# A change to a kernel

A Trainium2 kernel in raw Bass. Each change is traced through the code before it is run; then its result is given, and at the end why.

## The inputs

From the reference program:

~~~python
D_MODEL = 1024
BATCH = 1
SEQ = 512
DEPTH = 2
N_A_LAYERS = DEPTH // 2
N_B_LAYERS = DEPTH - N_A_LAYERS
EPS = 1e-6
A_HEADS = 8
A_DK = 128
A_DV = 256
A_QK_W = A_HEADS * A_DK
A_V_W = A_HEADS * A_DV
A_CONV_CH = 2 * A_QK_W + A_V_W
A_IN_W = A_CONV_CH + A_V_W + 2 * A_HEADS
CONV_W = 4
CHUNK = 64
B_Q_HEADS = 32
B_KV_HEADS = 4
B_GROUP = B_Q_HEADS // B_KV_HEADS
B_HD = 64
B_W = B_Q_HEADS * B_HD
B_KV_W = B_KV_HEADS * B_HD
WINDOW = 128
BLOCK = 128
N_BUCKETS = 32
MAX_DIST = 128
N_MIXERS = 2
POOL_WINDOWS = (2, 4, 8, 16)
N_POOL_GROUPS = len(POOL_WINDOWS)
POOL_GROUP_DIM = D_MODEL // N_POOL_GROUPS
CONV_KERNEL = 31
D_FF = ((8 * D_MODEL // 3 + 255) // 256) * 256
RMS_EPS = 1e-6
LN_EPS = 1e-5
FFN_RESIDUAL_WEIGHT = 0.5
N_POOL_LAYERS = len(range(0, DEPTH, N_MIXERS))
N_CONV_LAYERS = len(range(1, DEPTH, N_MIXERS))
_drawn_inputs = setup_inputs
def setup_inputs(seed=0):
    out = dict(first_inputs(seed))
    for name, value in second_inputs(seed + 1).items():
        if name != "x":
            out[name + "_2"] = value
    return out
def setup_inputs(seed=0):
    import zlib
    import numpy as np
    out = dict(_drawn_inputs(seed))
    spreads = {}
    factors = {'a_norm': 2.756,
     'a_o_gain': 4.891,
     'kv_norm': 8.0,
     'k_gain': 8.0,
     'b_norm': 8.0,
     'b_q_gain': 8.0,
     'b_sinks': 64.0,
     'pool_b_2': 200.0,
     'conv_b_pw1_2': 200.0,
     'conv_b_dw_2': 200.0,
     'conv_ln_b_2': 200.0,
     'conv_b_pw2_2': 200.0,
     'norm_g_2': 8.0,
     'ffn_w_in_2': 4.272,
     'ffn_w_out_2': 4.262,
     'pool_w_2': 2.956,
     'pool_scale_2': 32.184,
     'conv_w_pw1_2': 35.339,
     'conv_w_dw_2': 35.662,
     'conv_ln_g_2': 64.0,
     'conv_w_pw2_2': 26.998}
    for name, (base, spread) in spreads.items():
        noise = np.random.default_rng([zlib.crc32(name.encode()), seed]).standard_normal(out[name].shape)
        drawn = base * np.exp(spread * noise) if base else spread * noise
        out[name] = __import__('jax').numpy.asarray(drawn.astype(out[name].dtype))
    for name, factor in factors.items():
        out[name] = (out[name] * factor).astype(out[name].dtype)
    return out
~~~

## The kernel

This version passes the check below. Parts that the changes do not touch are left out, as marked.

~~~python
import math
from contextlib import ExitStack
import numpy as np
import concourse.bass as bass
from concourse import mybir
F32 = mybir.dt.float32
F32R = mybir.dt.float32r
ACT = mybir.ActivationFunctionType
ALU = mybir.AluOpType
P = 128
D = 1024
T = 512
KC = D // P
TC = T // P
A_HEADS, A_DK, A_DV, TAPS = 8, 128, 256, 4
A_QK_W, A_V_W = A_HEADS * A_DK, A_HEADS * A_DV
A_Z0 = 2 * A_QK_W + A_V_W
A_AB0 = A_Z0 + A_V_W
A_PAIRS = A_HEADS // 2
B_HEADS, B_KV, B_HD = 32, 4, 64
B_W, B_KV_W = B_HEADS * B_HD, B_KV * B_HD
WINDOW = 128
BUCKETS, MAX_DIST = 32, 128
FF = 2816
FF_STEPS = FF // 256
DW = 31
DW_PAD = DW // 2
SHIFTS = 4
PE_STEPS = 5
PE_TAPS = SHIFTS * PE_STEPS
POOL_PAD = 8
LEVELS = 5
BK = 32
TILE = 2048
MASKED = -1e30
EPS, LN_EPS = 1e-6, 1e-5
# ... lines 37 to 43 stand in the diff
T_B = T_KV + 2
T_FF = [len(TILES)]
TILES += FF_TILES
T_POOL = len(TILES)
TILES += "P"
T_FF.append(len(TILES))
TILES += FF_TILES
T_FF.append(len(TILES))
TILES += FF_TILES
T_PW1 = len(TILES)
TILES += "I" * 8
T_PW2 = len(TILES)
TILES += "O" * 4
T_FF.append(len(TILES))
TILES += FF_TILES
CHUNKS = {"I": 2, "O": 8, "F": 8, "P": 8}
CHUNK_CREDIT, SPLIT_CREDIT, IN_CREDIT, OUT_CREDIT = 1, 2, 4, 8
def chunks_before(t):
    return sum(CHUNKS[k] for k in TILES[:t])
def in_before(t):
    return 2 * TILES[:t].count("I") + 8 * TILES[:t].count("F")
def out_before(t):
    return 8 * (TILES[:t].count("O") + TILES[:t].count("P"))
def pairs_before(t):
    return TILES[:t].count("O") + TILES[:t].count("F")
def at(f, t, i, period):
    return f(t) if i is None else i * (f(t + period) - f(t)) + f(t)
class Marks:
    def __init__(self, sem, names):
        self.sem, self.names = sem, names
        self.n, self.pos, self.next = len(names), {x: k for k, x in enumerate(names)}, 0
        assert len(self.pos) == self.n
    def begin(self, eng, done=0):
        if done < self.n:
            eng.sem_inc(self.sem, self.n - done)
        self.next = -done
    def done(self, name, ins):
        assert self.names[self.next % self.n] == name, (name, self.names[self.next % self.n])
        self.next += 1
        ins.then_inc(self.sem, 1)
    def wait(self, eng, name, i=0):
        eng.wait_ge(self.sem, i * self.n + (self.n + self.pos[name] + 1))
    def before(self, eng, name, i=0):
        eng.wait_ge(self.sem, i * self.n + (self.pos[name] + 1))
def bucket_runs():
# ... lines 89 to 110 left out
def build(nc, x, a_norm, a_w_in, a_conv, a_A_log, a_dt_bias, a_o_gain, a_w_out, kv_norm, w_kv,
# ... lines 112 to 115 left out
    with ctx:
# ... lines 117 to 120 left out
        xT = sb("xT", [P, KC, T])
# ... lines 122 to 229 left out
        ps = ctx.enter_context(nc.psum_tensor("ps", [P, 8, T], F32))
# ... lines 231 to 233 left out
        chunk_done = sem("chunk_done")
        in_free = sem("in_free")
# ... lines 236 to 276 left out
        def round_tile(act, t, i=None, period=0):
            act.wait_ge(raw_loaded[t % 2], at(lambda u: 16 * (u // 2 + 1), t, i, period))
            if t >= 2 or i is not None:
                act.wait_ge(chunk_done, at(lambda u: chunks_before(u - 1) + CHUNK_CREDIT, t, i, period))
            nc.scalar.activation(w_hi[:, t % 2], w_raw[:, t % 2], ACT.Copy).then_inc(hi_done, 1)
        def split_tile(dve, t, i=None, period=0):
            dve.wait_ge(hi_done, at(lambda u: u + 1, t, i, period))
            nc.vector.tensor_tensor(w_lo[:, t % 2], w_raw[:, t % 2], w_hi[:, t % 2].bitcast(F32),
                                    ALU.subtract).then_inc(lo_done, 1)
        def arriving(pe, h_from, wh, wl, banks, read=None, behind={}):
            for k in range(KC):
                pe.wait_ge(h_ready, h_from + k + 1)
                for c in range(2):
# ... lines 290 to 295 left out
                    elif c == 1 and read is not None:
# ... lines 297 to 306 left out
        def pe_tile(pe, t, i=None, period=0, h_from=None, all_free=False, between=None, read=None, behind={}):
# ... lines 308 to 310 left out
            if kind == "I":
                bank = 2 * ((in_before(t) // 2) % 2)
                pe.wait_ge(in_free, at(in_before, t, i, period) + (IN_CREDIT if all_free else IN_CREDIT - 2))
# ... lines 314 to 334 left out
        def add_chunks(dve, t, ns, i=None, period=0, scale=1.0, bias=None, stat=None):
            for n in ns:
                dve.wait_ge(chunk_done, at(chunks_before, t, i, period) + (n + 1 + CHUNK_CREDIT))
                src = ps[:, 4 + n % 4]
                if bias is not None:
                    ins = nc.vector.scalar_tensor_tensor(xT[:, n], src, col(bias, n), xT[:, n], ALU.add, ALU.add)
                else:
                    ins = nc.vector.scalar_tensor_tensor(xT[:, n], src, scale, xT[:, n], ALU.mult, ALU.add)
                ins.then_inc(out_free, 1)
                if stat is not None and n >= 2:
                    dve_sum(dve, stat, n - 1)
        def wait_chunk(eng, t, c, i=None, period=0):
            eng.wait_ge(chunk_done, at(chunks_before, t, i, period) + (c + 1 + CHUNK_CREDIT))
        def out_added(eng, t, n):
            eng.wait_ge(out_free, out_before(t) + n + 1 + OUT_CREDIT)
        def in_all_free(eng, t, i=None, period=0):
            eng.wait_ge(in_free, at(in_before, t, i, period) + IN_CREDIT)
        def out_all_free(eng, t, i=None, period=0):
            eng.wait_ge(out_free, at(out_before, t, i, period) + OUT_CREDIT)
        def act_squares(act, m, ready, src=None):
            for n in range(KC):
# ... lines 356 to 358 left out
                elif m and n == 1:
                    act.wait_ge(stat_ready, m)
                elif m:
                    act.wait_ge(sum_ready, 7 * m)
                nc.scalar.activation(n_sq[:, n % 2], (xT if src is None else src)[:, n], ACT.Square).then_inc(sq_ready, 1)
        def pe_warm(n, bank):
            for _ in range(n):
                nc.tensor.matmul(ps[:, bank], ones[:], level_mask[:, 0:4], start=True, stop=True)
        def pe_sums(pe, m, t, bank=6, warm=0):
            pe_warm(warm, 0)
            out_all_free(pe, t)
# ... lines 370 to 384 left out
        def pe_stat(pe, m, t, warm=(0, 0, 0)):
            in_all_free(pe, t)
            pe_sums(pe, m, t, warm=warm[0])
            pe_warm(warm[1], 0)
            pe_spread(pe, m)
            pe_warm(warm[2], 0)
# ... lines 391 to 403 left out
        def dve_sum(dve, m, n):
# ... lines 405 to 407 left out
            nc.vector.tensor_tensor(n_sum[:], n_sq[:, 0] if n == 1 else n_sum[:], n_sq[:, n % 2],
                                    ALU.add).then_inc(sum_ready, 2 if n == 1 else 1)
# ... lines 410 to 424 left out
        def dve_rstd(dve, m, copied=False, meanwhile=None):
            dve.wait_ge(sq_ready, 8 * m + 8)
            dve.wait_ge(sum_ready, 7 * m + 7)
            nc.vector.tensor_tensor(n_sum[:], n_sum[:], n_sq[:, (KC - 1) % 2], ALU.add).then_inc(total_ready, 1)
# ... lines 429 to 435 left out
        def dve_h(dve, m, q, gain, prev_tile=None):
            rstd = n_rstd[:] if m in COPIED else ps[:, 7]
            for n in range(KC + 1):
                if n < KC:
# ... lines 440 to 446 left out
                    nc.vector.scalar_tensor_tensor(n_h[:, n % 2], xT[:, n], col(*gain(n)), rstd,
# ... lines 448 to 452 left out
        def act_h(act, q, after={}):
# ... lines 454 to 458 left out
        def act_gained(act, m, q, t, gain, last=None):
            for n in range(KC):
                out_added(act, t, n)
                nc.scalar.activation(h_hi[:, n], xT[:, n], ACT.Copy, scale=col(*gain(n))).then_inc(h_hi_ready, 1)
                if n == KC - 1 and last is not None and m != POOL_STAT:
                    round_tile(act, last)
# ... lines 465 to 468 left out
                nc.scalar.activation(n_sq[:, n % 2], xT[:, n], ACT.Square).then_inc(sq_ready, 1)
        def dve_gained(dve, q, gain, add):
            for n in range(KC + 1):
                if n < KC:
                    add(n)
                if n >= 1:
                    dve.wait_ge(h_hi_ready, 8 * q + n)
                    nc.vector.scalar_tensor_tensor(h_lo[:, n - 1], xT[:, n - 1], col(*gain(n - 1)),
                                                   h_hi[:, n - 1].bitcast(F32), ALU.mult, ALU.subtract
                                                   ).then_inc(h_ready, 1)
        def gp_sums(pool, m):
            pool.wait_ge(stat_ready, m)
            last = KC - 1 - len(SQUARES_LEFT.get(m, ()))
            for n in range(1, last + 1):
# ... lines 483 to 485 left out
                ins = nc.gpsimd.tensor_tensor(n_sum[:], n_sq[:, 0] if n == 1 else n_sum[:], n_sq[:, n % 2], ALU.add)
# ... lines 487 to 584 left out
        def dve_gates(dve):
# ... lines 586 to 591 left out
            gates_dve.done("z", v.tensor_tensor(g["t0"][:], abp[:, :, 8:16], wide(a_dt), ALU.add))
# ... lines 593 to 595 left out
            gates_dve.done("u", v.tensor_scalar(g["u"][:], g["t1"][:], 1.0, None, ALU.add))
            gates_dve.wait(dve, "u")
            gates_dve.done("um1", v.tensor_scalar(g["t0"][:], g["u"][:], -1.0, None, ALU.add))
# ... lines 599 to 605 left out
            gates_dve.done("l2", v.tensor_tensor(g["t1"][:], g["t1"][:], g["t2"][:], ALU.add))
            gates_dve.wait(dve, "l2")
            gates_dve.done("sp", v.tensor_tensor(g["t1"][:], g["t1"][:], g["t3"][:], ALU.add))
# ... lines 609 to 611 left out
        def dve_decays(dve):
# ... lines 613 to 618 left out
            gates_dve.done("neg", v.tensor_tensor(g["t3"][:], tot, g["neg_cum"][:], ALU.add))
# ... lines 620 to 625 left out
        def pe_filler(pe, tiles, i=None, period=0, h_from=None):
            def parts():
                for u in tiles:
                    pe.wait_ge(lo_done, at(lambda w: w + 1 + SPLIT_CREDIT, u, i, period))
                    wh, wl = w_hi[:, u % 2], w_lo[:, u % 2]
                    if h_from is not None and u == tiles[0]:
                        pe.wait_ge(in_free, in_before(u) + IN_CREDIT - 2)
                        arriving(pe, h_from, wh, wl, (0, 1))
                        for _ in range(2 * KC):
                            yield
                        continue
                    if TILES[u] == "F":
                        pe.wait_ge(pair_ready, pairs_before(u) + 1)
                        buf = pairs_before(u) % 2
                        for n in range(8):
                            pe.wait_ge(in_free, in_before(u) + (n - 1 + IN_CREDIT))
                            for k in range(2):
                                w, dst = slice(k * D + n * P, k * D + n * P + P), ps[:, n % 2]
                                nc.tensor.matmul(dst, wh[:, w], a_hi[:, buf, k], start=k == 0, stop=False)
                                nc.tensor.matmul(dst, wh[:, w], a_lo[:, buf, k], start=False, stop=False)
                                ins = nc.tensor.matmul(dst, wl[:, w], a_hi[:, buf, k], start=False, stop=k == 1)
                                if k == 1:
                                    ins.then_inc(chunk_done, 1)
                                yield
                        continue
                    for c in range(2):
                        pe.wait_ge(in_free, at(in_before, u, i, period) + (c - 1 + IN_CREDIT))
                        for k in range(KC):
                            w, dst = slice(k * 256 + c * P, k * 256 + c * P + P), ps[:, c]
                            nc.tensor.matmul(dst, wh[:, w], h_hi[:, k], start=k == 0, stop=False)
                            nc.tensor.matmul(dst, wh[:, w], h_lo[:, k], start=False, stop=False)
                            ins = nc.tensor.matmul(dst, wl[:, w], h_hi[:, k], start=False, stop=k == KC - 1)
                            if k == KC - 1:
                                ins.then_inc(chunk_done, 1)
                            yield
            left = parts()
            def emit(n=None):
                while n is None or n > 0:
                    if next(left, left) is left:
                        break
                    n = None if n is None else n - 1
            return emit
# ... lines 668 to 673 left out
        def pe_a_first(pe):
            n = pe_filler(pe, range(4), h_from=0)
# ... lines 676 to 680 left out
        def pe_a(pe, i):
# ... lines 682 to 685 left out
            fill = pe_filler(pe, range(k0, k0 + (4 if last_pair(i) else 6)), r, period)
            fill(20 if last_pair(i) else 4)
            out_all_free(pe, *a_tile_at(0, i))
# ... lines 689 to 810 left out
        def act_take_q(act, c, i):
            if isinstance(i, int) and i < 0:
# ... lines 813 to 818 left out
            elif not isinstance(i, int):
                n_dve.before(act, f"cv{c + 6}{TAPS - 1}", i)
            nc.scalar.activation(conv_in[:, c % 2, TAPS - 1:], ps[:, c % 2], ACT.Copy).then_inc(in_free, 1)
# ... lines 822 to 824 left out
        def act_a_first(act):
            n_act.begin(act, n_act.n)
            round_tile(act, 1)
            for c in (0, 1):
                act_take_q(act, c, -1)
            round_tile(act, 2)
# ... lines 831 to 833 left out
            round_tile(act, 3)
# ... lines 835 to 839 left out
            round_tile(act, 4)
# ... lines 841 to 844 left out
        def act_a(act, i):
            fn = nc.scalar.activation
            last, held = last_pair(i), held_pair(i)
            def take_z(c):
                t, r, period = a_tile_at(c // 2, i)
                wait_chunk(act, t, c % 2, r, period)
                fn(z_gate[:, c], ps[:, c % 2], ACT.Silu).then_inc(in_free, 1)
# ... lines 852 to 854 left out
            def rounded(k):
                if last:
                    k = {1: None, 2: 2, 3: 3, 4: None, 5: 4, 6: 5, 7: None}[k]
                    if k is not None:
                        round_tile(act, T_KV - 6 + k)
                elif held and k >= 6:
                    if k == 6:
                        round_tile(act, *a_tile_at(0, i + 1))
                else:
                    round_tile(act, *a_tile_at(k, i))
# ... lines 865 to 915 left out
            for c in range(TC):
# ... lines 917 to 923 left out
                elif c == 2:
# ... lines 925 to 957 left out
            if last:
                round_tile(act, T_KV)
            else:
                round_tile(act, *a_tile_at(1 if held else 0, i + 1))
# ... lines 962 to 967 left out
        def dve_tap(dve, c, j, i, n=None):
            v = nc.vector
            if j == 0:
# ... lines 971 to 974 left out
                dve.wait_ge(in_free, at(in_before, t, r, period) + (2 + IN_CREDIT))
            w = (0, 8)[c == 2] if c < 4 else 16 + c - 4
            step = 2 if c < 4 else 4
            for u in range(2):
# ... lines 979 to 984 left out
                else:
                    n_dve.wait(dve, f"cv{c + u}{j - 1}", i)
                    ins = v.scalar_tensor_tensor(dst, src, tap, dst, ALU.mult, ALU.add)
                n_dve.done(f"cv{c + u}{j}", ins)
        def dve_a_first(dve):
# ... lines 990 to 993 left out
            split_tile(dve, 1)
            dve.wait_ge(conv_pad, 1)
            convolved(0)
            split_tile(dve, 2)
            dve_gates(dve)
            convolved(2)
            split_tile(dve, 3)
# ... lines 1001 to 1003 left out
            split_tile(dve, 4)
            convolved(6)
        def dve_a(dve, i):
# ... lines 1007 to 1012 left out
            def split(k):
                if last:
                    k = {1: None, 2: 2, 3: 3, 4: None, 5: 4, 6: 5, 7: None}[k]
                    if k is not None:
                        split_tile(dve, T_KV - 6 + k)
                elif held and k >= 6:
                    if k == 6:
                        split_tile(dve, *a_tile_at(0, i + 1))
                else:
                    split_tile(dve, *a_tile_at(k, i))
            def held_adds(n):
                if last and n >= 0:
                    t = T_KV - 4 + n // 8
                    wait_chunk(dve, t, n % 8)
                    dve.wait_ge(in_free, in_before(t) + n % 8 + IN_CREDIT)
                    v.tensor_tensor(xT[:, n % 8], xT[:, n % 8], ps[:, n % 2], ALU.add).then_inc(in_free, 1)
# ... lines 1029 to 1071 left out
            for l in lv:
# ... lines 1073 to 1076 left out
                elif l == 2:
# ... lines 1078 to 1085 left out
                elif l == 2 and not last:
# ... lines 1087 to 1111 left out
            for c in range(TC - 1):
                for a in heads:
# ... lines 1114 to 1116 left out
                    else:
                        decayed = gate["last"][:, c, bass.ds(i * 2 + a, 1)]
                        ins = v.scalar_tensor_tensor(state[:, a], state[:, a], decayed, ps[:, 4 + a, A_DV:], ALU.mult, ALU.add)
# ... lines 1120 to 1126 left out
            for a in heads:
                t, r, period = a_tile_at(a, i)
                for d in range(2):
                    dve.wait_ge(in_free, at(in_before, t, r, period) + (d + 1 + IN_CREDIT))
# ... lines 1131 to 1153 left out
            if held:
                split_tile(dve, *a_tile_at(1, i + 1))
# ... lines 1156 to 1160 left out
            add_chunks(dve, t, range(0, 4), r, period)
            split(7)
            if last:
                add_chunks(dve, t, range(4, 8), r, period)
                split_tile(dve, T_KV)
                dve_gained(dve, 1, gain_of("kv_norm"), lambda n: add_chunks(dve, t + 1, (n,), r, period))
                return
            add_chunks(dve, t, (4,), r, period)
            dve_tap(dve, 6, 0, i)
            add_chunks(dve, t, (5,), r, period)
            dve_tap(dve, 6, 1, i)
            add_chunks(dve, t, (6, 7), r, period)
            dve_tap(dve, 6, 2, i)
            add_chunks(dve, t + 1, (0, 1), r, period)
            dve_tap(dve, 6, 3, i)
            add_chunks(dve, t + 1, (2, 3), r, period)
            split_tile(dve, 4 + NA, i, NA)
            add_chunks(dve, t + 1, range(4, 8), r, period)
        NB = 2 * len("IIO")
# ... lines 1180 to 1188 left out
        b_dve = Marks(sem("b_dve"), [f"{x}{pp}" for pp in range(2) for x in
                      [y for step in ("T0", "N0", "T1", "T2", "N1", "D1", "T3", "N2", "D2", "N3", "D3")
                         for y in {"T": [f"sk{step[1]}", f"add{step[1]}", f"top{step[1]}", f"neg{step[1]}", f"sd{step[1]}"],
# ... lines 1192 to 1197 left out
        def pe_kv(pe):
# ... lines 1199 to 1210 left out
            fill = pe_filler(pe, (T_B, T_B + 1), h_from=8 * 2)
# ... lines 1212 to 1244 left out
        def act_kv(act):
            fn = nc.scalar.activation
            round_tile(act, T_B)
            for c in range(2):
                act.wait_ge(in_free, in_before(T_KV) + c + 1 + IN_CREDIT)
# ... lines 1250 to 1254 left out
            round_tile(act, T_B + 1)
            q_act.begin(act, 6)
            b_act.begin(act, 2)
            in_all_free(act, T_B)
            for c in range(2):
                act_q_take(act, c, T_B, None, -1, 1)
            round_tile(act, T_B + 2)
# ... lines 1262 to 1272 left out
                act_z_take(act, c, T_B + 1, None, 1)
        def dve_kv(dve):
            v = nc.vector
            kv_dve.done("zeros", v.memset(head_ones[:], 0.0))
            kv_dve.wait(dve, "zeros")
            kv_dve.done("block0", v.memset(head_ones[0:B_HD, 0:B_HD], 1.0))
            kv_dve.done("block1", v.memset(head_ones[B_HD:P, B_HD:P], 1.0))
            split_tile(dve, T_KV + 1)
            dve_widen(dve, 1)
            dve_copied(dve, 1)
            def taken(c):
                wait_chunk(dve, T_KV + c // 2, c % 2)
                v.tensor_tensor(kvf[:, c], ps[:, c], n_rstd[:], ALU.mult).then_inc(in_free, 1)
            taken(0)
            taken(1)
            split_tile(dve, T_B)
            dve_h(dve, 1, 2, gain_of("b_norm"), prev_tile=T_KV + 1)
            kv_act.wait(dve, "root")
            kv_dve.done("rinv", v.reciprocal(tok[:, 0:16], tok[:, 0:16]))
            kv_dve.wait(dve, "rinv")
            for c in range(2):
                kv_dve.done(f"rw{c}", v.tensor_copy(
                    kv_sq[:, c].rearrange("p (n d) -> p n d", d=B_HD),
                    tok[:, 8 * c:8 * c + 8].rearrange("p (n o) -> p n o", o=1).to_broadcast([P, 8, B_HD])))
            split_tile(dve, T_B + 1)
            taken(2)
            taken(3)
            for c in range(2):
                kv_pe.wait(dve, f"rb{c}")
                kv_dve.done(f"n{c}", v.scalar_tensor_tensor(kvf[:, c], kvf[:, c], col("k_gain", 0), ps[:, 4 + c],
                                                            ALU.mult, ALU.mult))
            kv_pe.wait(dve, "kt")
            for u in range(2):
                kv_dve.done(f"kt{u}", v.tensor_copy(
                    k_tok[:, :, :, u, :].rearrange("p q j d -> p (q j) d"),
                    ps[:, 6:8].rearrange("p k t -> p (k t)").rearrange("p (n d) -> p n d", d=B_HD)))
            q_dve.begin(dve, 2)
            b_dve.begin(dve)
            split_tile(dve, T_B + 2)
            dve_q_scale(dve, -1, 1)
            kv_pe.wait(dve, "vr")
            kv_dve.done("vr", v.tensor_copy(v_rev[:].rearrange("p q j d -> p (q j d)"),
                                            ps[:, 6:8].rearrange("p k t -> p (k t)")))
        def width(b):
# ... lines 1317 to 1322 stand in the diff
            b_dve.wait(pe, f"add3{pp}", j)
            for c in range(2):
                q_act.wait(pe, f"sq{c}{pp}", j)
                q_pe.done(f"ss{c}{pp}", nc.tensor.matmul(ps[:, bank + c], head_ones[:], q_sq[:, c], start=True, stop=True))
        def pe_b(pe, j, pp):
            mm, tr = nc.tensor.matmul, nc.tensor.transpose
            m = lambda name, ins: b_pe.done(f"{name}{pp}", ins)
            last = last_step(j, pp)
            fill = (lambda n: None) if last else pe_filler(pe, (T_B + 2 + 3 * pp, T_B + 3 + 3 * pp), j, NB)
            def scores(b):
                if b == 0:
                    if pp:
                        q_dve.wait(pe, "nq10", j)
                    else:
                        q_dve.before(pe, "nq11", j)
                    b_act.before(pe, "vc1", j)
                else:
                    b_dve.wait(pe, f"add{b - 1}{pp}", j)
                for hh in range(4):
                    c, lo = hh // 2, B_HD * (hh % 2)
                    ins = mm(ps[:, 2 + hh % 2, c * 256:c * 256 + width(b)],
                             q_cur[lo:lo + B_HD, pp, c, b * P:b * P + P],
                             k_cur[lo:lo + B_HD, (3 - b) * P:(3 - b) * P + width(b)], start=True, stop=True)
                m(f"S{b}", ins)
            def turn(b):
                b_dve.wait(pe, f"pn{b}{pp}", j)
                if b:
                    b_act.wait(pe, f"pc{b - 1}{pp}", j)
# ... lines 1351 to 1357 stand in the diff
                for half in range(width(b) // P):
                    for hh in range(4):
                        ins = tr(ps[:, 4 + half, hh * P:hh * P + P], probs[:, b % 2, hh, half * P:half * P + P], ident[:])
                m(f"pt{b}", ins)
            def values(b):
                b_act.wait(pe, f"pc{b}{pp}", j)
                if b:
                    b_dve.wait(pe, f"pd{b}{pp}", j)
                n = width(b) // P
                for half in range(n):
                    for odd in range(2):
                        lo = B_HD * odd
                        ins = mm(ps[lo:lo + B_HD, 6 + b // 2, (b % 2) * 256:(b % 2) * 256 + 256], v_cur[:, b - half],
# ... lines 1371 to 1404 stand in the diff
            wait_chunk(act, t, c, i, NB)
            q_act.done(f"sq{c}{pp}", nc.scalar.activation(q_sq[:, c], ps[:, c], ACT.Square))
            nc.scalar.activation(q_cur[:, 1 - pp, c], ps[:, c], ACT.Copy).then_inc(in_free, 1)
        def act_z_take(act, c, t, i, pp):
            wait_chunk(act, t, c, i, NB)
            nc.scalar.activation(zb_gate[:, 1 - pp, c], ps[:, c], ACT.Silu).then_inc(in_free, 1)
        def act_q_root(act, j, pp, bank=2, meanwhile=None):
            for c in range(2):
                q_pe.wait(act, f"ss{c}{pp}", j)
                q_act.done(f"ln{c}{pp}", nc.scalar.activation(q_sq[:, c], ps[:, bank + c], ACT.Ln, bias=eps[:, 0:1], scale=1.0 / B_HD))
            if meanwhile is not None:
                meanwhile()
            for c in range(2):
                q_act.wait(act, f"ln{c}{pp}", j)
                q_act.done(f"rq{c}{pp}", nc.scalar.activation(q_sq[:, c], q_sq[:, c], ACT.Exp, scale=-0.5))
        def act_group(act, j):
            if not isinstance(j, int) or j:
                b_pe.wait(act, "pv31", j - 1)
            b_act.done("kc1", nc.scalar.activation(
                k_cur[:], k_rev[:, bass.ds(j, 1), :].rearrange("p o t -> p (o t)"), ACT.Copy))
            b_act.done("vc1", nc.scalar.activation(
                v_cur[:], v_rev[:, :, bass.ds(j, 1), :].rearrange("p q o d -> p q (o d)"), ACT.Copy))
        def act_b(act, j, pp):
            fn = nc.scalar.activation
            t = T_B + 2 + 3 * pp
            last = last_step(j, pp)
            m = lambda name, ins: b_act.done(f"{name}{pp}", ins)
            def exps(b):
                b_dve.wait(act, f"neg{b}{pp}", j)
                for hh in range(4):
                    p = probs[:, b % 2, hh, 0:width(b)]
                    ins = fn(p, p, ACT.Exp, bias=small["neg"][:, b % 2, hh:hh + 1], accum_out=small["sum"][:, b % 2, hh:hh + 1])
                m(f"ex{b}", ins)
                b_dve.wait(act, f"sd{b}{pp}", j)
                m(f"se{b}", fn(small["sinke"][:, b % 2], small["sinkd"][:, b % 2], ACT.Exp))
            def copy(b):
# ... lines 1441 to 1447 stand in the diff
            if not last:
                act_q_take(act, 0, t, j, j, pp)
            copy(1)
            exps(3)
            if not last:
                act_q_take(act, 1, t, j, j, pp)
            copy(2)
            if not last:
                round_tile(act, t + 2, j, NB)
            copy(3)
            def operand():
                for c in range(2):
                    b_dve.wait(act, f"gt{c}{pp}", j)
# ... lines 1461 to 1466 stand in the diff
                if pp == 1:
                    act_group(act, j + 1)
                act_z_take(act, 1, t + 1, j, pp)
                round_tile(act, t + 3, j, NB)
        def dve_q_scale(dve, j, pp):
            for c in range(2):
                q_act.wait(dve, f"rq{c}{pp}", j)
                q = q_cur[:, 1 - pp, c]
                q_dve.done(f"nq{c}{pp}", nc.vector.scalar_tensor_tensor(q, q, col("q_gain", 0), q_sq[:, c],
                                                                        ALU.mult, ALU.mult))
        def dve_b(dve, j, pp):
            v = nc.vector
            t = T_B + 2 + 3 * pp
            last = last_step(j, pp)
            m = lambda name, ins: b_dve.done(f"{name}{pp}", ins)
            own = lambda name: b_dve.wait(dve, f"{name}{pp}", j)
            sink = sinks[:, bass.ds(j * 8 + 4 * pp, 4)]
            def tops(b):
                b_pe.wait(dve, f"S{b}{pp}", j)
                if b == 0:
                    dve.wait_ge(bias_loaded[pp], j * 16 + 16)
                w, r = width(b), {k: x[:, b % 2] for k, x in small.items()}
                m(f"sk{b}", v.tensor_scalar(r["sink"], sink, 1.0, None, ALU.mult))
                for hh in range(4):
                    o = (hh // 2) * 256
                    ins = v.tensor_tensor_reduce(
                        out=probs[:, b % 2, hh, 0:w], in0=ps[:, 2 + hh % 2, o:o + w],
                        in1=bias_cur[:, pp, hh, 0:w], scale=1.0, scalar=-3.0e38, op0=ALU.add, op1=ALU.max,
                        accum_out=r["max"][:, hh:hh + 1])
                m(f"add{b}", ins)
                own(f"add{b}")
                m(f"top{b}", v.tensor_tensor(r["top"], r["max"], r["sink"], ALU.max))
                own(f"top{b}")
                m(f"neg{b}", v.tensor_scalar(r["neg"], r["top"], -1.0, None, ALU.mult))
                m(f"sd{b}", v.tensor_tensor(r["sinkd"], r["sink"], r["top"], ALU.subtract))
            def norms(b):
                w, r = width(b), {k: x[:, b % 2] for k, x in small.items()}
                b_act.wait(dve, f"se{b}{pp}", j)
                m(f"dn{b}", v.tensor_tensor(r["den"], r["sum"], r["sinke"], ALU.add))
                own(f"dn{b}")
                m(f"ri{b}", v.reciprocal(r["inv"], r["den"]))
                own(f"ri{b}")
                p = probs[:, b % 2, :, 0:w]
                m(f"pn{b}", v.tensor_tensor(p, p, r["inv"].rearrange("p (h o) -> p h o", o=1).to_broadcast([P, 4, w]),
                                            ALU.mult))
# ... lines 1512 to 1531 stand in the diff
                z = zb_gate[:, pp, c].rearrange("p (k b q) -> p k b q", k=2, b=2)
                m(f"gt{c}", v.tensor_tensor(z, z, o, ALU.mult))
            t_out, i = b_out_tile(j, pp)
            dve_pair(dve, t_out, zb_gate[:, pp], i, NB)
# ... lines 1536 to 1546 stand in the diff
            pe_tile(pe, t, h_from=8 * q, all_free=True)
            pe_sums(pe, m, t)
            pe_tile(pe, t + 1, between=lambda: pe_spread(pe, m))
            with pe.Fori(0, FF_STEPS // 2) as i:
                for r in range(2):
                    for k in range(3):
                        pe_tile(pe, t + 2 + 3 * r + k, i, 6)
            pe_tile(pe, t + 2 + 3 * (FF_STEPS - 1))
        def f_count(f, s, c, i=None):
            n = 2 * (FF_STEPS * f + s) + c + 1
            return n if i is None else i * 4 + n
        def ff_silu(act, t, c, i=None):
            act.wait_ge(in_free, at(in_before, t, i, 6) + (c + 1 + IN_CREDIT))
            nc.scalar.activation(f_gate[:, c], f_gate[:, c], ACT.Silu).then_inc(f_silu, 1)
        def gp_gated(pool, f, s, i=None):
            for c in range(2):
                pool.wait_ge(f_silu, f_count(f, s, c, i))
                nc.gpsimd.tensor_tensor(f_gate[:, c], f_gate[:, c], n_rstd[:], ALU.mult).then_inc(f_gated, 1)
        def gp_ff(pool, f):
            gp_gated(pool, f, 0)
            with pool.Fori(0, FF_STEPS // 2) as i:
                for r in range(2):
                    gp_gated(pool, f, 1 + r, i)
        def ff_round(act, f, t, i=None):
            for c in range(2):
                act.wait_ge(in_free, at(in_before, t, i, 6) + (c + 3 + IN_CREDIT))
                buf = a_buf(f, t)
                nc.scalar.activation(a_hi[:, buf, c], f_hid[:, c], ACT.Copy).then_inc(a_hi_ready, 1)
        def a_tile(f, t):
            s = (t - T_FF[f] + 1) // 3
            return T_FF[f] + 4 + 3 * s if s < FF_STEPS - 1 else T_FF[f] + 2 + 3 * (FF_STEPS - 1)
        def a_buf(f, t):
            return pairs_before(a_tile(f, t)) % 2
        def act_ff(act, f, m):
            t = T_FF[f]
            act_root(act, m)
            round_tile(act, t + 2)
            for c in range(2):
                ff_silu(act, t, c)
            ff_round(act, f, t)
            with act.Fori(0, FF_STEPS // 2) as i:
                for r in range(2):
                    u = t + 2 + 3 * r
                    round_tile(act, u + 1, i, 6)
                    ff_silu(act, u, 0, i)
                    round_tile(act, u + 2, i, 6)
                    ff_silu(act, u, 1, i)
                    round_tile(act, u + 3, i, 6)
                    ff_round(act, f, u, i)
            end = t + 2 + 3 * (FF_STEPS - 1)
            if end + 1 < len(TILES):
                round_tile(act, end + 1)
        def ff_scale(dve, t, c, i=None):
            wait_chunk(dve, t, c, i, 6)
            nc.vector.tensor_tensor(f_gate[:, c], ps[:, c], n_rstd[:], ALU.mult).then_inc(in_free, 1)
        def ff_product(dve, f, t, s, i=None):
            n = pairs_before(a_tile(f, t))
            dve.wait_ge(pair_ready, n if i is None else i * 2 + n)
            for c in range(2):
                wait_chunk(dve, t + 1, c, i, 6)
                dve.wait_ge(f_gated, f_count(f, s, c, i))
                nc.vector.tensor_tensor(f_hid[:, c], f_gate[:, c], ps[:, 2 + c], ALU.mult).then_inc(in_free, 1)
# ... lines 1609 to 1616 left out
        def dve_ff(dve, f, m, ending):
            t = T_FF[f]
            split_tile(dve, t + 1)
            dve_widen(dve, m)
            split_tile(dve, t + 2)
# ... lines 1622 to 1626 left out
            with dve.Fori(0, FF_STEPS // 2) as i:
                for r in range(2):
                    u = t + 2 + 3 * r
                    split_tile(dve, u + 1, i, 6)
                    ff_scale(dve, u, 0, i)
                    ff_scale(dve, u, 1, i)
                    split_tile(dve, u + 2, i, 6)
                    ff_product(dve, f, u, 1 + r, i)
                    add_chunks(dve, u + 2, range(0, 2), i, 6, scale=0.5)
                    split_tile(dve, u + 3, i, 6)
                    add_chunks(dve, u + 2, range(2, 4), i, 6, scale=0.5)
                    ff_pair(dve, f, u, i)
                    add_chunks(dve, u + 2, range(4, 8), i, 6, scale=0.5)
            ending(t + 2 + 3 * (FF_STEPS - 1))
        def dve_ff_next(dve, q, gain):
            def ending(end):
                split_tile(dve, end + 1)
                dve_gained(dve, q, gain, lambda n: add_chunks(dve, end, (n,), scale=0.5))
            return ending
        def dve_ff_stat(dve, m):
            def ending(end):
                add_chunks(dve, end, range(0, 8), scale=0.5, stat=m)
# ... lines 1649 to 1685 left out
        def pe_pool(pe, q):
# ... lines 1687 to 1713 left out
            in_all_free(pe, T_POOL)
            by_matrix(0)
            by_matrix(1)
            out_all_free(pe, T_POOL)
# ... lines 1718 to 1734 left out
        def act_pool(act, q):
            act_root(act, POOL_STAT, bank=4)
            for g in range(4):
                act_pool_out(act, g)
                if g == 2:
                    round_tile(act, T_POOL + 1)
        def dve_pool(dve, q, gain):
# ... lines 1742 to 1747 left out
            for n in range(KC):
                v.tensor_scalar(xT[:, n], xT[:, n], pool_bs[:, n:n + 1], None, ALU.add).then_inc(pool_biased, 1)
            def add(n):
                if n == 3:
                    split_tile(dve, T_POOL + 1)
                wait_chunk(dve, T_POOL, n)
                dve.wait_ge(pool_biased, n + 1)
                v.scalar_tensor_tensor(xT[:, n], ps[:, 4 + n % 4], col("pool_scale", n), xT[:, n], ALU.mult,
                                       ALU.add).then_inc(out_free, 1)
            dve_gained(dve, q, gain, add)
# ... lines 1758 to 1785 left out
        def pe_conv(pe, m, q):
# ... lines 1787 to 1789 left out
            with pe.Fori(0, KC // 2 - 1) as i:
                t = T_PW1 + NC
                pe_tile(pe, t, i, NC, between=lambda: pe.wait_ge(in_free, at(in_before, t, i, NC) + IN_CREDIT))
# ... lines 1793 to 1795 left out
            in_all_free(pe, T_PW2)
            for n in range(KC):
                if n in (KC - 4, KC - 3):
                    if n == KC - 4:
                        pe_warm(1, 2)
                    pe_taps(pe, n - (KC - 4))
                elif n == KC - 2:
                    pe_warm(1, 2)
# ... lines 1804 to 1814 left out
            pe_warm(6, 2)
# ... lines 1816 to 1864 left out
        def act_glu(act, base, i=None):
            t = T_PW1 + base
            if i is not None:
                round_tile(act, t + 1, i, NC)
            round_tile(act, t + 2, i, NC)
# ... lines 1870 to 1874 left out
        def act_conv(act, m):
# ... lines 1876 to 1879 left out
            for n in range(KC):
# ... lines 1881 to 1883 left out
                elif n < 2:
# ... lines 1885 to 1901 left out
            round_tile(act, T_PW2 + 1)
# ... lines 1903 to 1907 left out
            for s in (2, 3):
# ... lines 1909 to 1911 left out
                round_tile(act, T_PW2 + s)
            round_tile(act, T_PW2 + 4)
        def dve_glu(dve, base, i=None):
            v, t = nc.vector, T_PW1 + base
            for c in range(2):
# ... lines 1917 to 1923 left out
                v.tensor_tensor(own, ps[:, c:c + 1, :], rstd, ALU.mult).then_inc(in_free, 2)
                dve.wait_ge(glu_act, n + 1 if i is None else i * 2 + (n + 1))
                dve.wait_ge(in_free, at(in_before, t, i, NC) + (2 * c + 2 + IN_CREDIT))
                v.scalar_tensor_tensor(own, own, bias, glu_s[:, c:c + 1], ALU.add, ALU.mult).then_inc(glu_done, 1)
        def dve_taps(dve, i, taps):
            v = nc.vector
            dve.wait_ge(glu_done, 2 * i + 2)
            for j in taps:
                for c in range(2):
                    y, src = dw_y[:, 2 * i + c], glu[:, 2 * i + c, j:j + T]
                    tap = col("dw", j * KC + 2 * i + c)
                    if j == PE_TAPS:
                        ins = v.tensor_scalar(y, src, tap, col("dw_b", 2 * i + c), ALU.mult, ALU.add)
                    else:
                        dve.wait_ge(dw_step, i * DW_STEPS + 2 * (j - PE_TAPS) + c - 1)
                        ins = v.scalar_tensor_tensor(y, src, tap, y, ALU.mult, ALU.add)
                    ins.then_inc(dw_step, 1)
        def dve_taps_add(dve, i, c):
            dve.wait_ge(dw_step, i * DW_STEPS + DW_STEPS - 1 + c)
            dve.wait_ge(taps_done, 2 * i + c + 3)
            nc.vector.tensor_tensor(dw_y[:, 2 * i + c], dw_y[:, 2 * i + c], ps[:, 4 + c], ALU.add).then_inc(taps_added, 1)
        def dve_conv(dve, m):
# ... lines 1946 to 1949 left out
            split_tile(dve, T_PW1 + 1)
            dve_widen(dve, m - 1)
            split_tile(dve, T_PW1 + 2)
# ... lines 1953 to 1955 left out
            for i in range(KC // 2):
                t = T_PW1 + NC + 2 * i
                if i < KC // 2 - 1:
                    split_tile(dve, t + 1)
# ... lines 1960 to 1966 left out
                if i < KC // 2 - 1:
                    split_tile(dve, t + 2)
# ... lines 1969 to 1972 left out
            for n in range(KC):
                ln_dve.done(f"c{n}", v.scalar_tensor_tensor(dw_y[:, n], ps[:, 0], -1.0 / D, dw_y[:, n], ALU.mult, ALU.add))
            for n in range(2):
                dve.wait_ge(sq_ready, 8 * m + 2 * n + 6)
                ln_dve.done(f"p{n}", v.tensor_tensor(squares[2 * n], squares[2 * n], squares[2 * n + 1], ALU.add))
# ... lines 1978 to 1988 left out
            split_tile(dve, T_PW2 + 1)
            add_chunks(dve, T_PW2, (0, 1))
            scaled(5)
            dve_pair(dve, T_PW2 + 1, dw_y[:, 2:4])
            add_chunks(dve, T_PW2, (2, 3))
            scaled(6)
            scaled(7)
            for s in range(3):
                add_chunks(dve, T_PW2 + s, range(4 if s == 0 else 2, 8))
                if s < 2:
                    add_chunks(dve, T_PW2 + s + 1, range(0, 2))
                    dve_pair(dve, T_PW2 + s + 2, dw_y[:, 2 * s + 4:2 * s + 6])
                    split_tile(dve, T_PW2 + s + 2)
            split_tile(dve, T_FF[3])
            dve_gained(dve, 8, gain_of("norm_g", 5 * KC), lambda n: add_chunks(dve, T_PW2 + 3, (n,), bias="pw2_b"))
# ... lines 2004 to 2108 left out
        def gp_a(pool, i):
            mask4 = causal[:].rearrange("p (o q) -> p o q", o=1).to_broadcast([P, TC, P])
            pool.wait_ge(gate_loaded, i * 32 + 32)
            for a in heads:
                a_gp.done(f"msk{a}", nc.gpsimd.tensor_tensor(by_chunk(masked[:, a]), by_chunk(g_wide[:, a]), mask4, ALU.add))
# ... lines 2114 to 2123 left out
            for a in heads:
# ... lines 2125 to 2128 left out
                a_gp.done(f"osum{a}", nc.gpsimd.tensor_tensor(square[:, 2 * a], square[:, 2 * a], square[:, 2 * a + 1], ALU.add))
# ... lines 2130 to 2143 left out
        def act_setup(act):
            act.sem_inc(in_free, IN_CREDIT)
        wab_round, wab_ready = sem("wab_round"), sem("wab_ready")
        def dve_setup(dve):
# ... lines 2148 to 2150 left out
            for k in range(KC):
                dve.wait_ge(setup_pe, k + 1)
                v.tensor_copy(xT[:, k], ps[:, 2 + k % 6]).then_inc(x_ready, 1)
# ... lines 2154 to 2157 left out
        def dve_first_tile(dve):
            dve.wait_ge(wab_round, 1)
            nc.vector.tensor_tensor(wab_lo[:], wab_raw[:], wab_hi[:].bitcast(F32), ALU.subtract).then_inc(wab_ready, 1)
            split_tile(dve, 0)
# ... lines 2162 to 2174 left out
        def act_last(act, m, t):
            nc.scalar.activation(table_junk[:], eps[:, 0:1], ACT.Sqrt).then_inc(junk_ready, 1)
            for n in range(KC):
# ... lines 2178 to 2180 left out
                elif n == 1:
# ... lines 2182 to 2184 left out
                nc.scalar.activation(n_sq[:, n % 2], xT[:, n], ACT.Square).then_inc(sq_ready, 1)
                nc.scalar.activation(dw_y[:, n], xT[:, n], ACT.Copy, scale=col("final_g", n)).then_inc(y_gained, 1)
# ... lines 2187 to 2201 left out
        def pe_last(pe, m):
            def turned(q, ns):
                for n in ns:
# ... lines 2205 to 2207 left out
                if KC - 1 in ns:
                    ins.then_inc(y_pe, 1)
            in_all_free(pe, len(TILES))
# ... lines 2211 to 2225 left out
        T_A_END, T_B_END = T_KV, T_FF[0]
        def added(t):
            return lambda e, n: out_added(e, t, n)
        def end_of(f):
            return T_FF[f] + 2 + 3 * (FF_STEPS - 1)
# ... lines 2231 to 2234 left out
        def _(sp):
# ... lines 2236 to 2257 left out
            def b_step(j, pp):
                t = T_B + 2 + 3 * pp
                for k, c in enumerate((0, B_W)):
                    load(sp, t + k, cols256(b_w_in[0], bass.ds(j * 512 + (256 * (pp + 1) + c), 256)), j, NB)
                load(sp, t + 2, rows256(b_w_out[0], bass.ds(j * 512 + 256 * pp, 256)), j, NB)
# ... lines 2263 to 2266 left out
            load(sp, T_FF[0] - 1, rows256(b_w_out[0], slice(B_W - 256, B_W)))
            def ff(f):
                t, (l, k) = T_FF[f], FF_W[f]
# ... lines 2270 to 2327 left out
        def _(act):
# ... lines 2329 to 2333 left out
            round_tile(act, 0)
# ... lines 2335 to 2343 left out
            round_tile(act, T_KV + 1)
# ... lines 2345 to 2352 left out
            act_gained(act, 2, 3, T_B_END - 1, gain_of("norm_g", 0), last=T_FF[0] + 1)
# ... lines 2354 to 2356 left out
            act_gained(act, 4, 5, T_POOL, gain_of("norm_g", 2 * KC), last=T_FF[1] + 1)
            act_ff(act, 1, 4)
            act_gained(act, 5, 6, end_of(1), gain_of("norm_g", 3 * KC), last=T_FF[2] + 1)
# ... lines 2360 to 2364 left out
            act_gained(act, 8, 8, T_PW2 + 3, gain_of("norm_g", 5 * KC), last=T_FF[3] + 1)
# ... lines 2366 to 2446 left out
~~~

## The check

Each version is built for the chip and then run in the instruction-level simulator with its race detector on. The run must end, and the outputs must be finite and agree with the reference within bounds. A version can fail by a data race, a semaphore race, a deadlock, NaN or inf, wrong values, a read of memory that it has not written, or a refusal by the build. The simulator fills memory that was never written with NaN and refuses most reads of bytes that still belong to an earlier tile. The race detector takes semaphore waits and drains, with what follows from them, as order. Queue order serves between TensorE's matmuls and transposes, except in the row-tile case below; on another engine it does not order a compute instruction's write after an earlier compute instruction's read, whatever the distance. It also counts as data races, when nothing orders them, two engines on one PSUM bank and 32-partition quadrant, reads included; two matmuls from different row tiles of one tiling mode into one bank and quadrant; and two Pool instructions in which different Q7 cores both read or both write the same 16 partitions, the cores being counted from each operand's start partition. A wait on an engine's compute instruction covers its earlier compute instructions. Most reads of SBUF or PSUM bytes last written under another tensor's name are refused, padding included.

## Change 1, to the kernel above

~~~diff
--- before.py
+++ after.py
@@ -37,7 +37,7 @@
 A_BODY = "IIIIIIOO"
 A_TILES = "IIII" + A_BODY * (A_PAIRS - 2) + "IIIIII" + "IIFFOO"
 B_STEPS = B_HEADS // 4
-B_TILES = "II" + "IIO" * (B_STEPS - 1) + "O"
+B_TILES = "II" + "IIO" * (B_STEPS - 2) + "IIF" + "O"
 FF_TILES = "II" + "IIO" * (FF_STEPS - 1) + "O"
 TILES = A_TILES + "II" + B_TILES
 T_KV = len(A_TILES)
@@ -1317,6 +1317,8 @@
             return P if b == 0 else 2 * P
         def b_out_tile(j, pp):
             return (T_B + 4 + 3 * pp, j) if pp == 0 or not last_step(j, pp) else (T_FF[0] - 1, None)
+        def held_step(j, pp):
+            return isinstance(j, int) and 2 * j + pp == B_STEPS - 2
         def last_step(j, pp):
             return isinstance(j, int) and 2 * j + pp == B_STEPS - 1
         def pe_q_squares(pe, j, pp, bank=2):
@@ -1351,7 +1353,9 @@
                     if b > 1:
                         b_dve.wait(pe, f"pd{b - 1}{pp}", j)
                 else:
-                    if pp == 0:
+                    if last:
+                        out_all_free(pe, T_FF[0] - 2)
+                    elif pp == 0:
                         out_all_free(pe, T_B + 2, j, NB)
                     else:
                         out_all_free(pe, T_B + 2 + 3, j, NB)
@@ -1371,34 +1375,37 @@
                                  probs_T[:, b % 2, half, odd::2, :], start=half == 0, stop=half == n - 1)
                 m(f"pv{b}", ins)
             if last:
-                in_all_free(pe, T_FF[0])
-                fill = lambda n: pe_warm(1 if n else 0, 0)
+                fill = pe_filler(pe, (T_FF[0] - 2,))
             scores(0)
-            fill(4)
+            fill(1 if last else 4)
             scores(1)
-            fill(4)
+            fill(3 if last else 4)
             turn(0)
             scores(2)
-            fill(4)
+            fill(2 if last else 4)
             values(0)
+            fill(3 if last else 0)
             turn(1)
             scores(3)
-            fill(4)
+            fill(1 if last else 4)
             values(1)
+            fill(2 if last else 0)
             turn(2)
             if not last:
                 pe_q_squares(pe, j, pp)
-            fill(3)
+            fill(1 if last else 3)
             values(2)
-            fill(2)
+            fill(0 if last else 2)
             turn(3)
             fill(3)
             values(3)
             if last:
-                pe_warm(2, 0)
+                pe_warm(2, 2)
             else:
                 fill(8)
                 fill(0)
+            if held_step(j, pp):
+                return
             t, i = b_out_tile(j, pp)
             pe_tile(pe, t, i, NB)
         def act_q_take(act, c, t, i, j, pp):
@@ -1441,7 +1448,8 @@
                 b_pe.wait(act, f"pt{b}{pp}", j)
                 m(f"pc{b}", fn(probs_T[:, b % 2, 0].rearrange("p h q -> p (h q)"), ps[:, 4], ACT.Copy))
             exps(0)
-            round_tile(act, t + 1, j, NB)
+            if not last:
+                round_tile(act, t + 1, j, NB)
             exps(1)
             copy(0)
             exps(2)
@@ -1461,6 +1469,7 @@
                     fn(a_hi[:, pp, c], zb_gate[:, pp, c], ACT.Copy).then_inc(a_hi_ready, 1)
             if last:
                 operand()
+                round_tile(act, T_FF[0])
             else:
                 act_q_root(act, j, pp, meanwhile=operand)
                 act_z_take(act, 0, t + 1, j, pp)
@@ -1512,20 +1521,31 @@
             def copy(b):
                 b_pe.wait(dve, f"pt{b}{pp}", j)
                 m(f"pd{b}", v.tensor_copy(probs_T[:, b % 2, 1].rearrange("p h q -> p (h q)"), ps[:, 5]))
+            def held_add(*ns):
+                for n in ns if last else ():
+                    wait_chunk(dve, T_FF[0] - 2, n)
+                    v.tensor_tensor(xT[:, n], xT[:, n], ps[:, n % 2], ALU.add).then_inc(in_free, 1)
             tops(0)
             norms(0)
             tops(1)
-            split_tile(dve, t + 1, j, NB)
+            if not last:
+                split_tile(dve, t + 1, j, NB)
+            held_add(0, 1)
             tops(2)
             norms(1)
+            held_add(2)
             copy(1)
             tops(3)
+            held_add(3)
             norms(2)
+            held_add(4)
             copy(2)
             norms(3)
+            held_add(5)
             copy(3)
             if not last:
                 split_tile(dve, t + 2, j, NB)
+            held_add(6, 7)
             b_pe.wait(dve, f"pv3{pp}", j)
             for c in range(2):
                 o = ps[:, 6:8].rearrange("p k (b c q) -> p c k b q", b=2, c=2)[:, c]
@@ -1536,11 +1556,14 @@
             if not last:
                 dve_q_scale(dve, j, pp)
             if last:
+                split_tile(dve, T_FF[0])
                 dve_gained(dve, 3, gain_of("norm_g", 0), lambda n: add_chunks(dve, t_out, (n,), i, NB))
             else:
-                add_chunks(dve, t_out, range(0, 2), i, NB)
+                if not held_step(j, pp):
+                    add_chunks(dve, t_out, range(0, 2), i, NB)
                 split_tile(dve, t + 3, j, NB)
-                add_chunks(dve, t_out, range(2, 8), i, NB)
+                if not held_step(j, pp):
+                    add_chunks(dve, t_out, range(2, 8), i, NB)
         f_silu, f_gated = sem("f_silu"), sem("f_gated")
         def pe_ff(pe, f, m, q):
             t = T_FF[f]
~~~

### Trace

1. The diff, hunk by hunk.
 - `B_TILES`: the seventh "IIO" becomes "IIF", so tile T_B+22 (= T_FF[0]-2) changes kind; `in_before` and `out_before` shift after it.
 - `held_step`: true for static j=3, pp=0.
 - `turn(0)`: in the last step, `out_all_free(pe, T_FF[0] - 2)`.
 - `pe_b`, last step: `in_all_free` and bank-0 warm-ups go; a filler over tile T_FF[0]-2 arrives on banks 0/1; closing warm-ups go to bank 2; the held step skips `pe_tile`.
 - `act_b`: the rounding of T_FF[0] moves behind `operand()`.
 - `dve_b`: `held_add` (xT, banks 0/1, `in_free`); the split of T_FF[0] moves; the held step skips `add_chunks`.

2. Counters. B is now II, six IIO, IIF, O. Do the periodic forms `at(f, t, 3, 6)` still hold? `at` extrapolates from tiles T_B+2.., which are unchanged. For tiles up to T_B+22 every earlier tile is as before, so the result is exact. For T_B+23, extrapolation counts tile 22 as an O: chunks 8 (F also 8) and one pair (F also one) agree, while `in_before` and `out_before` would be 8 off. In step (3,0) tile T_B+23 appears only in `round_tile(act, t + 3, j, NB)` and `split_tile(dve, t + 3, j, NB)`, which use loads, chunks and hi counts. The old `out_all_free(pe, T_B + 2 + 3, j, NB)` would have been 8 high at j=3; the new `if last` branch replaces it with the direct count. The bank `2 * ((in_before(t) // 2) % 2)` gains 4 before the modulus, so it is unchanged.

3. Pair buffer. A has 4 + 4 pairs (two bodies "OO", then "FFOO"), so T_B+4 is pair 8 and tile 22 is pair 14: buf 0, which step pp=0 fills. The filler waits `pair_ready` for 15. The last O is pair 15, buf 1. The last step writes a_hi[:, 1], last read by tile T_B+19, whose chunks DVE added in step (2,1). The weight slice `k * D + n * P` fits the rows256 load made for that tile. The buffers agree.

4. Filler length. Tile F yields 8 × 2 = 16 times. The last-step fills are 1, 3, 2, 3, 1, 2, 1, 0, 3, sum 16. Cumulative 1, 4, 6, 9, 10, 12, 13, 13, 16: the final `chunk_done` increment is emitted.

5. Can `in_free` be met by a wrong increment? Let B = in_before(T_FF[0]-2). Chunk 0 waits B+3, chunk 1 waits B+4. The second z take of step (3,0), on ACT, is the one missing at B+3. If `held_add(0)` came first, chunk 1 could overwrite bank 1 unread. The A version has an extra `dve.wait_ge(in_free, ...)`; the new one does not. However `held_add(0, 1)` stands after `norms(0)`, whose `b_act.wait(dve, f"se0{pp}", j)` is on an ACT instruction of the last step, behind `act_z_take(act, 1, ...)`. A wait on an engine's compute instruction covers its earlier compute instructions, so the z take is complete before DVE's first increment. Every later increment of this stretch is DVE's alone, in order.

6. Banks 0/1. Chunk 2 waits B+5, i.e. held_add 0; chunk 7 waits B+10, i.e. held_add 5. Each add waits its own chunk, and ACT takes nothing from these banks in the last step. The next bank user, T_FF[0], enters with `all_free=True`, B+8+4, so all eight adds are over. Other matmuls between the halves of a chunk lie in banks 2 to 7; by the Trainium skill's page on PSUM, `first_mm` clears bits only in its own bank, so partial sums survive.

7. Deadlock, in PE order.
 - Chunks 0 and 1 need only step (3,0). Turn 0 needs pn0, scores(2) needs add1; both precede `held_add(0, 1)`.
 - Chunk 2 needs add 0. Chunk 3 needs add 1. Chunk 4 needs add 2, behind tops(2) (S2 issued) and norms(1) (se1, needing no later PE work; ACT's copy(0) follows pt0, issued).
 - Chunk 5 needs add 3, behind copy(1) (pt1 issued) and tops(3) (S3 issued); chunk 3 is complete.
 - Chunk 6 needs add 4, behind norms(2); chunk 4 completed at unit 10.
 - Chunk 7 needs add 5, behind copy(2) and norms(3); pt2 is issued and chunk 5 is complete.
 - Adds 6 and 7 follow copy(3), which needs pt3, issued before chunk 7. No cycle appears.

8. xT on DVE: does queue order have to carry add n to the later `add_chunks` of T_FF[0]-1? The Trainium skill's Vector engine page warns that the drain does not make same-engine read-after-write safe. Here ACT's `operand` waits gt, which covers the held adds; PE's last tile consumes that operand; and `add_chunks` waits its chunk. The earlier xT writes of step (2,1) are covered through ACT's waits on DVE marks in step (3,0) and DVE's waits back. Ordered.

9. Banks 4 to 7 without the O tile. Banks 4/5 were read by pc3 and pd3, waited in the previous `values(3)`. Banks 6/7 were read by gt of step (3,0), before `add0` of the last step, which PE waits before scores(1), ahead of values(0). `out_all_free` covers tile 19's adds. Warm-ups on bank 2: tops(3) was its last reader and turn(3) waits pn3 behind it.

10. Weight slots. Rounding T_FF[0] waits all chunks of tile 22, now emitted inside `pe_b`, so w_hi[:, 0] is free; the split follows hi_done. Rounds remain in order 22, 23, 24, 25 and splits likewise. SP's load of T_FF[0] depends on slot 0's earlier split, made in step (3,0). The PE tile T_FF[0]-1 needs lo_done for tile 23, split in step (3,0), so ACT's wait does not close a circle.

11. Removed waits. The dropped hi_done wait between tops(1) and tops(2): reuse of `small[..., 0]` is covered by se0, and of probs half 0 by S2, which follows pt0 on PE. Nothing rested on the split.

12. Operands: `held_add` takes xT and one PSUM source in fp32, legal for DVE. The driver loops and `dve_pair` are left out; `last_step` needs static j=3, consistent with `held_step`.

13. No fault stands. The riskiest access is PE's chunk 1 into bank 1, closed by the se0 wait in `norms(0)` ahead of `held_add(0, 1)`. The forecast is a pass.

Verdict before the run: it passes the check (chance of passing: 87 in 100).

### Result

The version passed the check. It also gave the right result on a Trainium2 chip.

## Why change 1 passed

A near version failed with a data race:

~~~text
PsumBankConflict: PSUM bank conflict (core 0): PE WRITE(ps) and the earlier DVE READ(ps) both use PSUM bank 0, partitions 0-31, and nothing orders them: the earlier instruction is DVE instruction #1226 and engine PE is only synchronized with DVE instructions through #1225.
Prior Instruction I-5011 : DVE TensorTensor wait:S[chunk_done]>=204 out=[dt.float32@xT_set+3072:[[4096, 128], [1, 512]]] in=[dt.float32@xT_set+3072:[[4096, 128], [1, 512]], dt.float32@ps_set:[[4096, 128], [1, 512]]] op=AluOpType.add  update:S[in_free]++1
[cut]
~~~

From that version to this one:

~~~diff
--- before.py
+++ after.py
@@ -1401,5 +1401,5 @@
             values(3)
             if last:
-                pe_warm(2, 0)
+                pe_warm(2, 2)
             else:
                 fill(8)
~~~

The warm-up matmuls after `values(3)` are the place most easily broken. In the last step chunk 6 of the held tile lies in bank 0, and `held_add(6, 7)` reads it after `copy(3)`. PE has no wait on that add there: chunk 7 waits only for `in_free` B+10 (add 5), with B = `in_before` of the held tile, and `values(3)` waits for `pc3` and `pd3`, the latter set by `copy(3)`.

`pe_warm(2, 2)` keeps this right. Bank 2 was last read by `tops(3)`, and `turn(3)` waits for `pn3`, which comes later on DVE.

The near version wrote `pe_warm(2, 0)`. Its message shows the DVE add at xT+3072, which is 6 × 512, so n = 6. Its wait, 204, is 196 chunks before the held tile + 6 + 1 + the credit of 1. PE is synchronised through #1225, likely `copy(3)`, and the add is #1226.

Before the change, `in_all_free(pe, T_FF[0])` and the absence of a held tile protected the bank 0 warm-ups. The rule, that two engines may not use one bank and quadrant unordered, is in the message and in the Trainium skill's page on PSUM, which calls it a hardware error. The near version on a chip: not run.

The trace in hindsight. The forecast was right. Step 9 decided it for the line that the near version changes: "turn(3) waits pn3 behind it" closes bank 2. Step 6 covers the other users of banks 0 and 1. The last step ranks chunk 1 into bank 1 as riskiest; that access is sound, but the near run shows another close one, bank 0 at the closing warm-ups, whose danger the trace did not spell out.

Recounted: fills sum to 16, the held tile is pair 14, chunk 7 waits B+10, and `T_FF[0]` waits B+12. 

Step 10's load of `T_FF[0]` and step 12's driver rest on left-out lines; the pass settles both for the simulator, and the chip run gave the right result.

To carry over. When deferred work is put into a PSUM bank that dummy matmuls also use, check that a wait on PE before each dummy covers the last reader of that bank, not merely the reader before it.
